# A change to a kernel

A Trainium2 kernel in Tile. Each change is traced through the code before it is run; then its result is given, and at the end why.

## The inputs

From the reference program:

~~~python
D_MODEL = 2048
BATCH = 1
SEQ = 256
DEPTH = 2
N_EVEN = (DEPTH + 1) // 2
N_ODD = DEPTH // 2
A_HEAD_DIM = 64
A_HEADS = D_MODEL // 128
A_KV_HEADS = A_HEADS // 8
A_WIDTH = A_HEADS * A_HEAD_DIM
A_KV_WIDTH = A_KV_HEADS * A_HEAD_DIM
WINDOW = 128
A_BLOCK = 128
ROPE_THETA = 10000.0
B_HEAD_DIM = 128
B_HEADS = (D_MODEL // 2) // B_HEAD_DIM
B_WIDTH = B_HEADS * B_HEAD_DIM
B_CHUNK = 16
LB_FLOOR = 1e-30
C_HEAD_DIM = 128
C_HEADS = D_MODEL // C_HEAD_DIM
C_WIDTH = C_HEADS * C_HEAD_DIM
C_BLOCK = 128
EVEN_SPLITS = [A_WIDTH, A_KV_WIDTH, A_KV_WIDTH, A_WIDTH, B_WIDTH, B_WIDTH, B_WIDTH, B_WIDTH]
EVEN_IN = sum(EVEN_SPLITS)
EVEN_MIX = A_WIDTH + B_WIDTH
ODD_IN = 4 * C_WIDTH
EPS = 1e-6
HEAD_DIM = 128
N_HEADS = D_MODEL // HEAD_DIM
BRANCH_WIDTH = N_HEADS * HEAD_DIM
DSWA_PATTERNS = ((128, 1), (512, 4), (2048, 16))
N_GROUPS = 3
DSWA_QBLOCK = 128
MOBA_BLOCK = 256
MOBA_TOPK = 3
MOBA_QCHUNK = 16
N_MIXERS = 2
N_A = (DEPTH + 1) // 2
N_B = DEPTH // 2
NEG = -1e30
def setup_inputs(seed=0):
    out = dict(first_inputs(seed))
    for name, value in second_inputs(seed + 1).items():
        if name != "x":
            out[name + "_2"] = value
    return out
def setup_inputs(seed=0):
    import zlib
    import numpy as np
    out = dict(_drawn_inputs(seed))
    spreads = {}
    factors = {'ln_even': 4.323,
     'q_norm_a': 8.0,
     'k_norm_a': 8.0,
     'sinks_a': 8.0,
     'g_norm_b': 6.285,
     'ln_odd': 5.235,
     'norm_w_2': 8.0,
     'mod_b_2': 5.685,
     'final_norm_w_2': 2.843}
    for name, (base, spread) in spreads.items():
        noise = np.random.default_rng([zlib.crc32(name.encode()), seed]).standard_normal(out[name].shape)
        drawn = base * np.exp(spread * noise) if base else spread * noise
        out[name] = __import__('jax').numpy.asarray(drawn.astype(out[name].dtype))
    for name, factor in factors.items():
        out[name] = (out[name] * factor).astype(out[name].dtype)
    return out
~~~

## The kernel

This version passes the check below. Parts that the changes do not touch are left out, as marked.

~~~python
from collections import deque
from contextlib import ExitStack
import numpy as np
import concourse.bass as bass
import concourse.tile as tile
from concourse import mybir
from concourse._compat import with_exitstack
F32 = mybir.dt.float32
F32R = mybir.dt.float32r
I32 = mybir.dt.int32
AF = mybir.ActivationFunctionType
ALU = mybir.AluOpType
AX = mybir.AxisListType
D = 2048
NT = 256
NKC = 16
EPS = 1e-6
NEG = -1e30
RAW_B, HI_B, LO_B = 4, 5, 4
PAGE_B, T2_B = 9, 10
C_ID, C_ONE, C_NONE, C_NU, C_LT, C_LE, C_LET, C_GTT, C_COS, C_SIN = (
    0, 128, 256, 384, 512, 640, 768, 896, 1024, 1088)
C_W = 1152
L_W = 1536
def _consts():
    i = np.arange(128)
    cp = np.zeros((128, C_W), np.float32)
# ... lines 28 to 45 left out
        same = (i[:, None] // (2 * m)) == (i[None, :] // (2 * m))
# ... lines 47 to 58 left out
    def __init__(self):
        self.hi = [None] * 4
        self.lo = [None] * 4
class Chunk:
    def __init__(self, w, c0, n, mode="x", bm=False, done=None, done_b=None, kind="in"):
        self.w, self.c0, self.n, self.mode, self.bm = w, c0, n, mode, bm
        self.done, self.done_b, self.kind = done, done_b, kind
        self.ps = None
        self.pieces = []
        self.started = set()
class Raw:
    def __init__(self, kind, src, k, n):
        self.kind, self.src, self.k, self.n = kind, src, k, n
        self.t = None
        self.left = 0
class Piece:
    def __init__(self, raw, k0, nk, n, kc0):
        self.raw, self.k0, self.nk, self.n, self.kc0 = raw, k0, nk, n, kc0
        self.hi = self.lo = None
class ModUnit:
    def __init__(self, raw, part, col, kg, j):
        self.raw, self.part, self.col, self.kg, self.j = raw, part, col, kg, j
@with_exitstack
def two_stacks_kernel(ctx: ExitStack, tc: tile.TileContext, A, out, layers="EODM"):
    nc = tc.nc
    V, S, G, PE = nc.vector, nc.scalar, nc.gpsimd, nc.tensor
    P = lambda **k: ctx.enter_context(tc.tile_pool(**k))
    p_c = P(name="c", bufs=1)
# ... lines 87 to 96 left out
    def page(n="pg"):
        return p_pg.tile([128, 1024], F32, tag="pg", name=n)
    def t2(n="t2"):
        return p_t2.tile([128, 512], F32, tag="t2", name=n)
    def sm(n="sm"):
        return p_sm.tile([128, 16], F32, tag="sm", name=n)
    def bank(n="bk"):
        return p_pb.tile([128, 512], F32, tag="b", name=n)
    def act32r(n):
        return p_act.tile([128, 4, 256], F32R, tag="a", name=n)
    def mm(o, l, r, start=True, stop=True, **k):
        PE.matmul(o, l, r, start=start, stop=stop, skip_group_check=True, **k)
    def tr(o, i):
        PE.transpose(o, i, ident)
    def act(o, i, f, **k):
        S.activation(o, i, f, **k)
    def tt(o, a, b, op):
        V.tensor_tensor(o, a, b, op=op)
    def ts(o, a, s1, s2, op0, op1=None):
        if op1 is None:
            V.tensor_scalar(o, a, s1, None, op0=op0)
        else:
            V.tensor_scalar(o, a, s1, s2, op0=op0, op1=op1)
    def stt(o, a, s, b, op0, op1):
        V.scalar_tensor_tensor(o, a, s, b, op0=op0, op1=op1)
    MUL, ADD, SUB, MAX, MIN = ALU.mult, ALU.add, ALU.subtract, ALU.max, ALU.min
    x = p_c.tile([128, 2, D], F32, name="x")
    cp = p_c.tile([128, C_W], F32, name="cp")
    mh = p_c.tile([128, 16], F32, name="mh")
    cs = p_c.tile([128, 16], F32, name="cs")
    ident = cp[:, C_ID:C_ID + 128]
    ones = cp[:, C_ONE:C_ONE + 128]
    pri, bg = deque(), deque()
    width = [2]
    def adv(g):
        try:
            next(g)
            return True
        except StopIteration:
            return False
    def pump(npri=1):
        for _ in range(npri):
            if pri and not adv(pri[0]):
                pri.popleft()
        for g in list(bg)[:width[0]]:
            if not adv(g):
                bg.remove(g)
    def flush_pri():
        while pri:
            if not adv(pri[0]):
                pri.popleft()
    def flush_until(cond, what):
        n = 0
        while not cond():
            pump()
            n += 1
            assert n < 4000, what
    units = deque()
    raws = deque()
    live_raw = [0]
    n_hi, n_lo = [0], [0]
    hi_ptr = deque()
    def dma_ahead():
        while raws and live_raw[0] < RAW_B:
            r = raws.popleft()
            r.t = p_raw.tile([128, 2048], F32, tag="r", name="raw")
            nc.sync.dma_start(r.t.rearrange("p (k n) -> p k n", n=r.n), r.src)
            live_raw[0] += 1
    def raw_done(r):
        r.left -= 1
        if r.left == 0:
            live_raw[0] -= 1
    def split_hi():
        while hi_ptr and n_hi[0] < HI_B and hi_ptr[0].raw.t is not None:
            p = hi_ptr.popleft()
            p.hi = p_hi.tile([128, 1024], F32R, tag="h", name="whi")
            act(p.hi, p.raw.t[:, p.k0 * p.n:(p.k0 + p.nk) * p.n], AF.Copy)
            n_hi[0] += 1
    def split_lo(maxmod=2):
        nm = 0
        while units:
            u = units[0]
            if u.raw.t is None:
                return
            if isinstance(u, ModUnit):
                if nm >= maxmod:
                    return
                nm += 1
                mod_unit(u)
            else:
                if n_lo[0] >= LO_B or u.hi is None:
                    return
                u.lo = p_lo.tile([128, 1024], F32R, tag="l", name="wlo")
                V.tensor_sub(u.lo, u.raw.t[:, u.k0 * u.n:(u.k0 + u.nk) * u.n], u.hi.bitcast(F32))
                n_lo[0] += 1
            units.popleft()
            raw_done(u.raw)
            dma_ahead()
    def ahead():
        split_hi()
        split_lo()
        dma_ahead()
        split_hi()
    def release(p):
        p.hi = p.lo = None
        n_hi[0] -= 1
        n_lo[0] -= 1
# ... lines 204 to 209 left out
        kc = u.kg * 4 + u.j
# ... lines 211 to 217 left out
    def mod_fin(key):
# ... lines 219 to 225 left out
        bk = bank("mb")
# ... lines 227 to 230 left out
        if col == 3:
# ... lines 232 to 242 left out
            dr = p_dr.tile([D], F32, name=f"mod{i}{p}")
            G.dma_start(dr.rearrange("(a b) -> a b", b=128), r[0:16, 0:128])
            mod_row[part] = dr
    def mod_units(parts):
# ... lines 247 to 257 left out
        return us
    def silu_gen(ps, dst, after=None):
        a = dst
        act(a, ps, AF.Abs)
        yield
        act(a, a, AF.Exp, scale=-1.0)
        yield
        act(a, a, AF.Ln, bias=1.0)
        yield
        stt(a, ps, 0.0, a, MIN, SUB)
        yield
        act(a, a, AF.Exp)
        yield
        tt(a, a, ps, MUL)
        if after is not None:
            after()
    def silu2_gen(ps, dst):
        act(dst, ps, AF.Tanh, scale=0.5)
        yield
        stt(dst, dst, 1.0, ps, ADD, MUL)
    class Norm:
        def __init__(self, s_src, sh_src=None):
            self.s_src, self.sh_src = s_src, sh_src
            self.ss = None
# ... lines 282 to 287 left out
            self.ht = Act()
        def prefetch(self, c0, n):
            t = t2("sb")
            G.dma_start(t[:, 0:n], self.s_src()[c0:c0 + n].partition_broadcast(128))
            self.sb[c0] = t
        def load_shift(self):
            if self.sh_src is not None:
                self.sh = [page("sh"), page("sh")]
                for k in range(2):
                    G.dma_start(self.sh[k], self.sh_src()[k * 1024:(k + 1) * 1024].partition_broadcast(128))
        def chunk(self, c0, n, bs, last=True):
            if self.ss is None:
                self.ss = sm("ss")
                V.memset(self.ss, 0.0)
            q = c0 // 512
            if self.xs[q] is None:
                self.xs[q] = p_act.tile([128, 2, 512], F32, tag="a", name="xs")
            o = c0 - q * 512
            for b in bs:
                j = t2("junk")
                act(j[:, 0:n], x[:, b, c0:c0 + n], AF.Square,
                    accum_out=self.ss[:, b * 8 + self.idx[b]:b * 8 + self.idx[b] + 1])
                self.idx[b] += 1
            sb = self.sb[c0]
            if len(bs) == 2:
                tt(self.xs[q][:, :, o:o + n], x[:, :, c0:c0 + n],
                   sb[:, None, 0:n].to_broadcast([128, 2, n]), MUL)
            else:
                b = bs[0]
                tt(self.xs[q][:, b, o:o + n], x[:, b, c0:c0 + n], sb[:, 0:n], MUL)
        def rstd(self, b):
            r = sm("rstd")
            V.tensor_reduce(r[:, 0:1], self.ss[:, b * 8:b * 8 + 8], axis=AX.X, op=ADD)
            ts(r[:, 0:1], r[:, 0:1], 1.0 / D, EPS, MUL, ADD)
            G.tensor_tensor(r[:, 1:2], r[:, 0:1], mh[:, 0:1], op=ALU.pow)
            self.r[b] = r[:, 1:2]
        def hq(self, b):
            self.h[b] = [page("h"), page("h")]
            for q in range(4):
                o = self.h[b][q // 2][:, (q % 2) * 512:(q % 2) * 512 + 512]
                if self.sh is not None:
                    stt(o, self.xs[q][:, b, :], self.r[b],
                        self.sh[q // 2][:, (q % 2) * 512:(q % 2) * 512 + 512], MUL, ADD)
                else:
                    ts(o, self.xs[q][:, b, :], self.r[b], None, MUL)
        def T(self, b, q, ht):
            if ht.hi[q] is None:
                ht.hi[q] = act32r("hhi")
                ht.lo[q] = act32r("hlo")
            src = self.h[b][q // 2]
            bk = bank("hT")
            for j in range(4):
                c = (q % 2) * 512 + j * 128
                tr(bk[:, j * 128:(j + 1) * 128], src[:, c:c + 128])
            bv = bk.rearrange("p (k t) -> p k t", k=4)
            hi = ht.hi[q][:, :, b * 128:(b + 1) * 128]
            act(hi, bv, AF.Copy)
            V.tensor_sub(ht.lo[q][:, :, b * 128:(b + 1) * 128], bv, hi.bitcast(F32))
    yt = [Act()]
    def yT_gen(pg, q, gate=None):
        Y = yt[0]
        yield
        while gate is not None and not gate():
            yield
        yield
        yv = pg.rearrange("p (b f) -> p b f", b=2)
        Y.hi[q] = hi = act32r("yhi")
        lo = act32r("ylo")
        for k2 in range(2):
            bk = bank("yT")
            for k in range(2):
                for b in range(2):
                    kc = k2 * 2 + k
                    tr(bk[:, (k * 2 + b) * 128:(k * 2 + b + 1) * 128], yv[:, b, kc * 128:(kc + 1) * 128])
            bv = bk.rearrange("p (k t) -> p k t", k=2)
            act(hi[:, k2 * 2:k2 * 2 + 2, :], bv, AF.Copy)
            V.tensor_sub(lo[:, k2 * 2:k2 * 2 + 2, :], bv, hi[:, k2 * 2:k2 * 2 + 2, :].bitcast(F32))
            yield
        Y.lo[q] = lo
    def v3(ps):
        return ps.rearrange("p (b f) -> p b f", b=2)
    def ev_T(ps, scale, dst):
        t = page("qk")
        act(t, ps, AF.Copy, scale=scale)
# ... lines 372 to 386 left out
    def ev_copy(ps, dst):
        t = page("v")
        act(t, ps, AF.Copy)
        dst.append(t.rearrange("p (b f) -> p b f", b=2))
        yield
    def ev_silu(ps, dst):
        t = page("sg")
        yield from silu_gen(ps, t)
        dst.append(t.rearrange("p (b f) -> p b f", b=2))
    def ev_silu2(ps, dst):
        t = page("sg")
        yield from silu2_gen(ps, t)
        dst.append(t.rearrange("p (b f) -> p b f", b=2))
    def layer_E():
        cl = p_c.tile([128, L_W], F32, tag="cl", name="cl")
        nc.sync.dma_start(cl, A["const_e"])
        W = A["w_in_even"][0]
        tb = p_pg.tile([128, 1024], F32, tag="pg", name="ropetab")
        ms = p_t2.tile([128, 512], F32, tag="t2", name="emisc")
# ... lines 406 to 417 left out
        G.dma_start(sinkb, A["sinks_a"][0].partition_broadcast(128))
        G.dma_start(gn, A["g_norm_b"][0].partition_broadcast(128))
        G.dma_start(lbt, A["lower_bounds"][0].rearrange("(h p) -> p h", p=128))
        cos = cp[:, C_COS:C_COS + 64].rearrange("p (b f) -> p b f", b=2)
        sin = cp[:, C_SIN:C_SIN + 64].rearrange("p (b f) -> p b f", b=2)
        tabs = []
        def setup():
            for k, (w, sc) in enumerate([(qw, 0.125), (kw, 1.0)]):
                Ct = tb[:, k * 256:k * 256 + 128].rearrange("p (b f) -> p b f", b=2)
                St = tb[:, k * 256 + 128:k * 256 + 256].rearrange("p (b f) -> p b f", b=2)
                w1 = w[:, None, 0:32].to_broadcast([128, 2, 32])
                w2 = w[:, None, 32:64].to_broadcast([128, 2, 32])
                stt(Ct[:, :, 0:32], cos, sc, w1, MUL, MUL)
                stt(Ct[:, :, 32:64], cos, sc, w2, MUL, MUL)
                stt(St[:, :, 0:32], sin, -sc, w2, MUL, MUL)
                stt(St[:, :, 32:64], sin, sc, w1, MUL, MUL)
                tabs.append((Ct, St))
            tt(lb, lbt, lbt, SUB)
            act(lb, lb, AF.Exp)
            V.reciprocal(colA, lb)
            tt(lb, lb, colA, MUL)
            tt(lb, lb, lb, SUB)
            ts(col1, lb, -1.0, 1.0, MUL, ADD)
            ts(colA, lb, 1e-30, None, MAX)
            tt(colk, lb, colA, SUB)
            act(colC, col1, AF.Ln)
            act(colA, colA, AF.Ln, scale=float(2.0 ** 60))
            ts(colA, colA, float(60 * np.log(2.0)), None, SUB)
            tt(colCA, colC, colA, SUB)
        st = {}
        def rope(src, H, tab, outp):
# ... lines 449 to 454 left out
            yield
            r = sm("rq")
            V.tensor_reduce(r[:, 0:2 * H], sq[:, 0:2 * n].rearrange("p (g d) -> p g d", d=64), axis=AX.X, op=ADD)
            ts(r[:, 0:2 * H], r[:, 0:2 * H], 1.0 / 64, EPS, MUL, ADD)
            r2 = sm("rq2")
            G.tensor_tensor(r2[:, 0:2 * H], r[:, 0:2 * H], mh[:, 0:2 * H], op=ALU.pow)
            yield
            q4 = sq[:, 0:2 * n].rearrange("p (b h d) -> p b h d", b=2, d=64)
            rb = r2[:, 0:2 * H].rearrange("p (b h) -> p b h", b=2)
            tt(q4, s4, rb[:, :, :, None].to_broadcast([128, 2, H, 64]), MUL)
            yield
            t = page("rt")
            t4 = t[:, 0:2 * n].rearrange("p (b h d) -> p b h d", b=2, d=64)
            bc = lambda a, w: a[:, :, None, :].to_broadcast([128, 2, H, w])
            tt(t4[:, :, :, 0:32], q4[:, :, :, 32:64], bc(St[:, :, 0:32], 32), MUL)
            tt(t4[:, :, :, 32:64], q4[:, :, :, 0:32], bc(St[:, :, 32:64], 32), MUL)
            yield
            tt(q4, q4, bc(Ct, 64), MUL)
            yield
            tt(outp, q4, t4, ADD)
        def ev_kv(ps):
            pv = v3(ps)
            st["v"] = va = t2("va").rearrange("p (b f) -> p b f", b=2)[:, :, 0:128]
            act(va, pv[:, :, 128:256], AF.Copy)
            kz = page("kz").rearrange("p (v z t) -> p v z t", v=2, z=2)
            G.memset(kz, 0.0)
            akr = t2("akr").rearrange("p (b v z d) -> p b v z d", b=2, v=2, z=2)
            yield from rope(pv[:, :, 0:128], 2, tabs[1], akr[:, :, :, 0, :])
            for b in range(2):
                V.tensor_copy(akr[:, b, :, 1, :], akr[:, b, :, 0, :])
            yield
            bk = bank("kT")
            for v in range(2):
                for b in range(2):
                    tr(bk[:, (v * 2 + b) * 128:(v * 2 + b + 1) * 128],
                       akr[:, b, v, :, :].rearrange("p z d -> p (z d)"))
            bv = bk.rearrange("p (v t) -> p v t", v=2)
            act(kz[0:64, :, 0, :], bv[0:64], AF.Copy)
            V.tensor_copy(kz[64:128, :, 1, :], bv[64:128])
            st["kz"] = kz
            yield
        def ev_q(ps, c):
            aqr = page("aqr")
            yield from rope(v3(ps), 8, tabs[0], aqr.rearrange("p (b h d) -> p b h d", b=2, d=64))
            yield
            yield
            qT = page("aqT").rearrange("p (k t) -> p k t", k=4)
            av = aqr.rearrange("p (b f) -> p b f", b=2)
            for b in range(2):
                bk = bank("aqT")
                for k in range(4):
                    tr(bk[:, k * 128:(k + 1) * 128], av[:, b, k * 128:(k + 1) * 128])
                act(qT[:, :, b * 128:(b + 1) * 128], bk.rearrange("p (k t) -> p k t", k=4), AF.Copy)
                yield
            st["q", c] = qT
        def ev_g(ps, c):
            t = page("ag")
            yield from silu_gen(ps, t)
            st["g", c] = t.rearrange("p (b f) -> p b f", b=2)
            st["y", c] = page("ya").rearrange("p (b f) -> p b f", b=2)
            st["ny", c] = 0
            for p in range(4):
                bg.append(pair(c, p))
        def pair(c, p):
            qT, kz, va, sg, y = st["q", c], st["kz"], st["v"], st["g", c], st["y", c]
            X, Yb = bank("X"), bank("Y")
            for b in range(2):
                mm(X[:, b * 256:(b + 1) * 256], qT[:, p, b * 128:(b + 1) * 128],
                   kz[:, c, :, b * 128:(b + 1) * 128])
            mm(Yb[:, 0:256], qT[:, p, 128:256], kz[:, c, :, 0:128])
            s = t2("s")
            G.memset(s[:, 0:256], NEG)
            act(s[:, 256:512], Yb[:, 0:256], AF.Copy)
            s4 = s.rearrange("p (g j) -> p g j", g=4)
            yield
            V.copy_predicated(s4, cp[:, None, C_LE:C_LE + 128].bitcast(I32).to_broadcast([128, 4, 128]),
                              X.rearrange("p (g j) -> p g j", g=4))
            m = sm("m")
            V.tensor_reduce(m[:, 0:4], s4, axis=AX.X, op=MAX)
            h0 = c * 8 + p * 2
            snk = sinkb[:, None, h0:h0 + 2].to_broadcast([128, 2, 2])
            m22 = m[:, 0:4].rearrange("p (b z) -> p b z", b=2)
            tt(m22, m22, snk, MAX)
            ts(m[:, 4:8], m[:, 0:4], -1.0, None, MUL)
            tt(m[:, 8:12].rearrange("p (b z) -> p b z", b=2), snk, m22, SUB)
            yield
            l = sm("l")
            for k in range(4):
                act(s4[:, k, :], s4[:, k, :], AF.Exp, bias=m[:, 4 + k:5 + k], accum_out=l[:, k:k + 1])
            act(l[:, 8:12], m[:, 8:12], AF.Exp)
            yield
            tt(l[:, 0:4], l[:, 0:4], l[:, 8:12], ADD)
            V.reciprocal(l[:, 4:8], l[:, 0:4])
            yield
            bk = bank("pT")
            for k in range(4):
                tr(bk[:, k * 128:(k + 1) * 128], s4[:, k, :])
            pT = page("pT")
            act(pT[:, 0:256], bk[:, 0:256], AF.Copy)
            b2 = bk[:, 256:512].rearrange("p (z i) -> p z i", z=2)
            for o, cm in ((256, C_LET), (512, C_GTT)):
                tt(pT[:, o:o + 256].rearrange("p (z i) -> p z i", z=2), b2,
                   cp[:, None, cm:cm + 128].to_broadcast([128, 2, 128]), MUL)
            yield
            yield
            ob = bank("oA")
            v0, v1 = va[:, 0, c * 64:c * 64 + 64], va[:, 1, c * 64:c * 64 + 64]
            for z in range(2):
                mm(ob[:, z * 64:z * 64 + 64], pT[:, z * 128:(z + 1) * 128], v0)
                mm(ob[:, 128 + z * 64:192 + z * 64], pT[:, 256 + z * 128:384 + z * 128], v1, stop=False)
                mm(ob[:, 128 + z * 64:192 + z * 64], pT[:, 512 + z * 128:640 + z * 128], v0, start=False)
            yield
            o = s
            tt(o[:, 0:256].rearrange("p (g d) -> p g d", g=4), ob[:, 0:256].rearrange("p (g d) -> p g d", g=4),
               l[:, 4:8, None].to_broadcast([128, 4, 64]), MUL)
            tt(y[:, :, p * 128:(p + 1) * 128], o[:, 0:256].rearrange("p (b f) -> p b f", b=2),
               sg[:, :, p * 128:(p + 1) * 128], MUL)
            st["ny", c] += 1
            if st["ny", c] == 4:
                bg.appendleft(yT_gen(st.pop(("y", c)).rearrange("p b f -> p (b f)"), c))
                st.pop(("q", c)), st.pop(("g", c))
        def ev_f(ps, hf):
            a, b1, n = page("fa"), page("fb"), page("fn")
            act(a, ps, AF.Abs)
            yield
            act(a, a, AF.Exp, scale=-1.0)
            yield
            act(a, a, AF.Ln, bias=1.0)
            yield
            stt(b1, ps, 0.0, a, MIN, SUB)
            stt(n, ps, 0.0, a, MAX, ADD)
            yield
            act(n, n, AF.Exp, scale=-1.0)
            for h in range(4):
                c = hf * 4 + h
                act(a[:, h * 256:(h + 1) * 256], b1[:, h * 256:(h + 1) * 256], AF.Abs, bias=colCA[:, c:c + 1])
            yield
            act(a, a, AF.Exp, scale=-1.0)
            for h in range(4):
                c = hf * 4 + h
                w = slice(h * 256, (h + 1) * 256)
                ts(n[:, w], n[:, w], col1[:, c:c + 1], colk[:, c:c + 1], MUL, ADD)
                ts(b1[:, w], b1[:, w], colC[:, c:c + 1], colA[:, c:c + 1], ADD, MAX)
            yield
            act(a, a, AF.Ln, bias=1.0)
            yield
            tt(b1, b1, a, ADD)
            st["lf", hf], st["k", hf] = b1, n
        def ev_bq(ps, hf):
            t = page("bq")
            yield from silu_gen(ps, t)
            st["bq", hf] = t
            bg.append(levels(hf))
        def ev_bi(ps, hf):
            t = page("bi")
            act(t, ps, AF.Copy)
            st["bi", hf] = t.rearrange("p (b f) -> p b f", b=2)
            yield
        def ev_bg(ps, hf):
            t = page("bg")
            yield from silu_gen(ps, t)
            t4 = t.rearrange("p (g d) -> p g d", d=128)
            tt(t4, t4, gn[:, None, :].to_broadcast([128, 8, 128]), MUL)
            st["bg", hf] = t.rearrange("p (b f) -> p b f", b=2)
        def levels(hf):
# ... lines 620 to 634 left out
            def expo(l):
                m = 1 << l
                E = page("E")
# ... lines 638 to 665 left out
            E = expo(0)
# ... lines 667 to 669 left out
            for l in range(1, 8):
# ... lines 671 to 674 left out
                E = En
# ... lines 676 to 695 left out
            yield
            r = sm("rB")
            for b in range(2):
                sq = t2("sqB")
                act(sq, os_[b], AF.Square)
                V.tensor_reduce(r[:, b * 4:b * 4 + 4], h4(sq), axis=AX.X, op=ADD)
            ts(r[:, 0:8], r[:, 0:8], 1.0 / 128, EPS, MUL, ADD)
            r2 = sm("rB2")
            G.tensor_tensor(r2[:, 0:8], r[:, 0:8], mh[:, 0:8], op=ALU.pow)
            while ("bg", hf) not in st:
                yield
            yield
            sg = st.pop(("bg", hf))
            y = page("yb")
            yv = y.rearrange("p (b f) -> p b f", b=2)
            for b in range(2):
                tt(h4(os_[b]), h4(os_[b]), r2[:, b * 4:b * 4 + 4, None].to_broadcast([128, 4, 128]), MUL)
                tt(yv[:, b, :], os_[b], sg[:, b, :], MUL)
            bg.appendleft(yT_gen(y, 2 + hf, gate=late))
            yield
        ch = []
        c = lambda c0, n, f, mode="x", bm=False: ch.append(Chunk(W, c0, n, mode, bm, done=f))
        c(1024, 256, lambda ps: pri.append(ev_kv(ps)), bm=True)
        for k in range(2):
            c(512 * k, 512, lambda ps, k=k: pri.append(ev_q(ps, k)))
            c(1280 + 512 * k, 512, lambda ps, k=k: pri.append(ev_g(ps, k)))
        for k in range(2):
            c(3328 + 512 * k, 512, lambda ps, k=k: pri.append(ev_f(ps, k)), "w")
            c(2304 + 512 * k, 512, lambda ps, k=k: pri.append(ev_bq(ps, k)), "w")
            c(4352 + 512 * k, 512, lambda ps, k=k: pri.append(ev_bi(ps, k)))
            c(5376 + 512 * k, 512, lambda ps, k=k: pri.append(ev_bg(ps, k)))
        return ch, setup
    def layer_O():
        W = A["w_in_odd"][0]
        def head(st, h):
            qT, kT, v, sg, y = st["q"][0], st["k"][0], st["v"][0], st["g"], st["y"]
            z = bank("z")
            mm(z[:, 0:256], kT[:, h, 0:128], qT[:, h, :])
            mm(z[:, 256:384], kT[:, h, 128:256], qT[:, h, 128:256])
            a = t2("oa")[:, 0:384]
            z = z[:, 0:384]
            act(a, z, AF.Abs)
            act(a, a, AF.Exp, scale=-1.0)
            act(a, a, AF.Ln, bias=1.0)
            yield
            nl = t2("onl")[:, 0:384]
            ls = t2("ols")[:, 0:384]
            stt(nl, z, 0.0, a, MAX, ADD)
            stt(ls, z, 0.0, a, MIN, SUB)
            dg = lambda t: t.rearrange("p (a b) -> p a b", b=128)[:, 0:3:2, :]
            lt = cp[:, None, C_LT:C_LT + 128].to_broadcast([128, 2, 128])
            tt(dg(nl), dg(nl), lt, MUL)
            yield
            yield
            rc = bank("rc")
            nu, no = cp[:, C_NU:C_NU + 128], cp[:, C_NONE:C_NONE + 128]
            mm(rc[:, 0:256], nu, nl[:, 0:256], stop=False)
            mm(rc[:, 128:256], no, nl[:, 256:384], start=False)
            mm(rc[:, 256:384], nu, nl[:, 256:384], start=False)
            tt(ls, ls, rc[:, 0:384], ADD)
            act(ls, ls, AF.Exp)
            yield
            tt(dg(ls), dg(ls), lt, MUL)
            yield
            yield
            while not st["g"]:
                yield
            o = bank("oO")
            vh = lambda b: v[:, b, h * 128:(h + 1) * 128]
            mm(o[:, 0:128], ls[:, 0:128], vh(0))
            mm(o[:, 128:256], ls[:, 128:256], vh(0), stop=False)
            mm(o[:, 128:256], ls[:, 256:384], vh(1), start=False)
            tt(y[:, :, h * 128:(h + 1) * 128], o[:, 0:256].rearrange("p (b f) -> p b f", b=2),
               st["g"][0][:, :, h * 128:(h + 1) * 128], MUL)
            st["n"] += 1
            if st["n"] == 4:
                bg.appendleft(yT_gen(st["yp"], st["i"], gate=late if st["i"] >= 2 else None))
                st.clear()
            yield
        def start(st):
            st["yp"] = page("yO")
            st["y"] = st["yp"].rearrange("p (b f) -> p b f", b=2)
            for h in range(4):
                bg.append(head(st, h))
        def then(gen, f):
            yield from gen
            f()
        ch = []
# ... lines 784 to 800 left out
    def layer_DM(which):
        W = A["a_w_in_2"][0] if which == "D" else A["b_w_in_2"][0]
        NG = 3 if which == "D" else 1
        cl_h = []
        def setup():
            if which == "D" or "D" not in layers:
                t = p_c.tile([128, L_W], F32, tag="cl", name="cld")
                nc.sync.dma_start(t, A["const_d"])
                cl_h.append(t)
                dm_const[:] = [t]
            else:
                cl_h.append(dm_const[0])
# ... lines 813 to 885 left out
        def then(gen, f):
            yield from gen
            f()
        ch = []
# ... lines 890 to 903 left out
    late_flag = [False]
    def late():
        return late_flag[0]
    def out_chunks(w, gate, nxt):
        ch = []
        for c0, n in ((0, 512), (512, 512), (1024, 512), (1536, 256), (1792, 256)):
            bm = c0 == 1792
            def evac(ps, bs, c0=c0, n=n, bm=bm):
                pv = v3(ps)[:, :, 0:n]
                gb = gates.pop(c0) if gate is not None and bs[-1] == 1 else gates.get(c0)
                if gate is not None:
                    if len(bs) == 2:
                        tmp = page("gx").rearrange("p (b f) -> p b f", b=2)[:, :, 0:n]
                        tt(tmp, pv, gb[:, None, 0:n].to_broadcast([128, 2, n]), MUL)
                        yield
                        tt(x[:, :, c0:c0 + n], x[:, :, c0:c0 + n], tmp, ADD)
                    else:
                        b = bs[0]
                        tmp = t2("gx")[:, 0:n]
                        tt(tmp, pv[:, b, :], gb[:, 0:n], MUL)
                        tt(x[:, b, c0:c0 + n], x[:, b, c0:c0 + n], tmp, ADD)
                else:
                    if len(bs) == 2:
                        tt(x[:, :, c0:c0 + n], x[:, :, c0:c0 + n], pv, ADD)
                    else:
                        b = bs[0]
                        tt(x[:, b, c0:c0 + n], x[:, b, c0:c0 + n], pv[:, b, :], ADD)
                if not bm:
                    yield
                nxt.chunk(c0, n, bs)
                if bm:
                    nxt.rstd(bs[0])
                    if final[0]:
                        store(nxt, bs[0])
                    else:
                        nxt.hq(bs[0])
            k = Chunk(w, c0, n, "x", bm, kind="out")
            k.evac = evac
            if bm:
                def done_b(ps, b, evac=evac):
                    flush_pri()
                    for _ in evac(ps, [b]):
                        pass
                k.done_b = done_b
                k.done = lambda ps: None
            else:
                k.done = lambda ps, evac=evac: pri.append(evac(ps, [0, 1]))
            ch.append(k)
        return ch
    final = [False]
    gates = {}
    def store(nn, b):
        ov = out[0].rearrange("(b p) f -> p b f", p=128)
        for q in range(4):
            o = t2("fo")
            ts(o, nn.xs[q][:, b, :], nn.r[b], None, MUL)
            nc.sync.dma_start(ov[:, b, q * 512:(q + 1) * 512], o)
    def make_pieces(c):
        wv = c.w.rearrange("(k p) n -> p k n", p=128)
        rk = 4 if c.n == 512 else 8
        for r0 in range(0, NKC, rk):
            r = Raw("w", wv[:, r0:r0 + rk, c.c0:c.c0 + c.n], rk, c.n)
            r.left = 2
            for j in range(2):
                c.pieces.append(Piece(r, j * rk // 2, rk // 2, c.n, r0 + j * rk // 2))
        return c.pieces
    lay = {"E": layer_E, "O": layer_O, "D": lambda: layer_DM("D"), "M": lambda: layer_DM("M")}
    row = lambda k: (lambda: mod_row[k])
    norm_of = {
        "E": lambda: Norm(lambda: A["ln_even"][0]),
        "O": lambda: Norm(lambda: A["ln_odd"][0]),
        "D": lambda: Norm(row((0, 1)), row((0, 0))),
# ... lines 976 to 978 left out
    w_out = {"E": A["w_out_even"][0], "O": A["w_out_odd"][0], "D": A["a_w_out_2"][0], "M": A["b_w_out_2"][0]}
    gate_of = {"E": None, "O": None, "D": (0, 2), "M": (1, 2)}
    mods = {"E": [(0, 1)], "O": [(0, 0)], "D": [(0, 2), (1, 1), (1, 0)], "M": [(1, 2)]}
    with tc.manual_schedule():
        S.preload_act_table_set("natural_log_exp_and_others")
        V.memset(mh, -0.5)
        norm = norm_of[layers[0]]()
        nc.sync.dma_start(cp, A["const_p"])
        xv = A["x"][0].rearrange("(b p) f -> p b f", p=128)
        for b in range(2):
            for k in range(2):
                nc.sync.dma_start(x[:, b, k * 1024:(k + 1) * 1024], xv[:, b, k * 1024:(k + 1) * 1024])
        for c0 in range(0, D, 512):
            norm.prefetch(c0, 512)
        G.dma_start(cs, A["c_2"][0].rearrange("(p k) -> p k", k=16))
        plans = []
        norms = [norm] + [norm_of[l]() for l in layers[1:]] + [norm_of["F"]()]
        for li, l in enumerate(layers):
            ch, setup = lay[l]()
            oc = out_chunks(w_out[l], gate_of[l], norms[li + 1])
            ws = []
            for c in ch:
                ws += make_pieces(c)
            mu = mod_units(mods[l]) if set(layers) & set("DM") else []
            seq, k = [], 0
            span = max(1, len(ws) - 16)
            for j, p in enumerate(ws):
                seq.append(p)
                while k < len(mu) and 16 + k * (span - 16) / len(mu) <= j:
                    seq.append(mu[k])
                    k += 1
            seq += mu[k:]
            po = [make_pieces(c) for c in oc]
            oseq = po[0][:6] + po[1][:6] + po[0][6:] + po[1][6:] + po[2] + po[3] + po[4]
            seq += oseq
            plans.append((l, ch, setup, oc, po))
            seen = set()
            for u in seq:
                units.append(u)
                if isinstance(u, Piece):
                    hi_ptr.append(u)
                if id(u.raw) not in seen:
                    seen.add(id(u.raw))
                    raws.append(u.raw)
        e1, e2 = sm("c1"), sm("c2")
        act(e1, cs, AF.Abs)
        act(e1, e1, AF.Exp, scale=-1.0)
        act(e1, e1, AF.Ln, bias=1.0)
        stt(e2, cs, 0.0, e1, MIN, SUB)
        act(e2, e2, AF.Exp)
        tt(cs, cs, e2, MUL)
        dma_ahead()
        for b in range(2):
            for c0 in range(0, D, 512):
                norm.chunk(c0, 512, [b])
            norm.rstd(b)
            norm.hq(b)
        norm.sb.clear()
        ahead()
        ht = Act()
        def mm_step(c, p, bs, act_, kcs=None):
            flush_until(lambda: (split_hi(), split_lo(), dma_ahead(), p.lo is not None)[-1], "split")
            if c.ps is None:
                c.ps = c.join.ps if getattr(c, "join", None) is not None else \
                    p_ps.tile([128, 1024], F32, tag="m", name="ps")
                c.off = 256 if getattr(c, "join", None) is not None else 0
            hi = p.hi.rearrange("p (k n) -> p k n", n=p.n)
            lo = p.lo.rearrange("p (k n) -> p k n", n=p.n)
            for k in range(p.nk):
                kc = p.kc0 + k
                ah, al = act_.hi[kc // 4][:, kc % 4, :], act_.lo[kc // 4][:, kc % 4, :]
                if c.mode == "x":
                    pv = c.ps.rearrange("p (b f) -> p b f", b=2)
                    for b in bs:
                        o = pv[:, b, c.off:c.off + c.n]
                        w = slice(b * 128, (b + 1) * 128)
                        st_ = kc == 0
                        mm(o, ah[:, w], hi[:, k, :], start=st_, stop=False)
                        mm(o, ah[:, w], lo[:, k, :], start=False, stop=False)
                        mm(o, al[:, w], hi[:, k, :], start=False, stop=kc == NKC - 1)
                else:
                    pv = c.ps.rearrange("p (f t) -> p f t", f=4)
                    for f in range(4):
                        w = slice(f * 128, (f + 1) * 128)
                        st_ = kc == 0 and f % 2 == 0
                        mm(pv[:, f, :], hi[:, k, w], ah, start=st_, stop=False)
                        mm(pv[:, f, :], hi[:, k, w], al, start=False, stop=False)
                        mm(pv[:, f, :], lo[:, k, w], ah, start=False, stop=kc == NKC - 1)
        for li, (l, ch, setup, oc, po) in enumerate(plans):
            norm, nxt = norms[li], norms[li + 1]
            width[0] = 3 if l == "E" else 2
            yt[0] = Act()
            late_flag[0] = False
            if setup is not None:
                setup()
            for ci, c in enumerate(ch):
                if c.bm:
                    ht = norm.ht
                    if li == 0:
                        for q in range(3):
                            norm.T(0, q, ht)
                    hooks = {(0, 0): [(0, 3)], (0, 3): [(1, 0)], (1, 0): [(1, 1)], (1, 1): [(1, 2)], (1, 2): [(1, 3)]}
                    for b in range(2):
                        for j, p in enumerate(c.pieces):
                            for tb_, tq in hooks.get((b, j), []):
                                norm.T(tb_, tq, ht)
                            mm_step(c, p, [b], ht)
                            if b == 1:
                                release(p)
                            ahead()
                            pump()
                    norm.h.clear()
                    norm.sh = None
                    norm.xs = None
                else:
                    for j, p in enumerate(c.pieces):
                        mm_step(c, p, [0, 1], ht)
                        release(p)
                        if ci == len(ch) - 1:
                            q = p.kc0 // 4
                            if p.kc0 + p.nk == (q + 1) * 4:
                                ht.hi[q] = ht.lo[q] = None
                                if q == 1:
                                    late_flag[0] = True
                        ahead()
                        pump()
                c.done(c.ps)
                c.ps = None if getattr(ch[min(ci + 1, len(ch) - 1)], "join", None) is not c else c.ps
            for c in ch:
                c.ps = None
            late_flag[0] = True
            final[0] = li == len(plans) - 1
            nxt_loaded = set()
            def prefetch(c):
                if gate_of[l] is not None:
                    t = t2("gate")
                    G.dma_start(t[:, 0:c.n], mod_row[gate_of[l]][c.c0:c.c0 + c.n].partition_broadcast(128))
                    gates[c.c0] = t
                nxt.prefetch(c.c0, c.n)
            def need(q):
                flush_until(lambda: yt[0].lo[q] is not None, f"y{q}")
            def run(c, ps_, bs=(0, 1), rel=True):
                for p in ps_:
                    need(p.kc0 // 4)
                    mm_step(c, p, bs, yt[0])
                    if rel:
                        release(p)
                    ahead()
                    pump()
            prefetch(oc[0])
            prefetch(oc[1])
            run(oc[0], po[0][:6])
            run(oc[1], po[1][:6])
            run(oc[0], po[0][6:])
            oc[0].done(oc[0].ps)
            oc[0].ps = None
            prefetch(oc[2])
            run(oc[1], po[1][6:])
            oc[1].done(oc[1].ps)
            oc[1].ps = None
            prefetch(oc[3])
            flush_until(lambda: not bg, "bg")
            run(oc[2], po[2])
            oc[2].done(oc[2].ps)
            oc[2].ps = None
            prefetch(oc[4])
            nxt.load_shift()
            run(oc[3], po[3])
            oc[3].done(oc[3].ps)
            oc[3].ps = None
            run(oc[4], po[4], [0], rel=False)
            oc[4].done_b(oc[4].ps, 0)
            for q in range(4):
                run(oc[4], po[4][q:q + 1], [1])
                yt[0].hi[q] = yt[0].lo[q] = None
                if q > 0 and not final[0]:
                    nxt.T(0, q - 1, nxt.ht)
            oc[4].done_b(oc[4].ps, 1)
            oc[4].ps = None
            nxt.sb.clear()
            gates.clear()
_INS = ['x', 'ln_even', 'w_in_even', 'q_norm_a', 'k_norm_a', 'sinks_a', 'lower_bounds', 'g_norm_b', 'w_out_even',
        'ln_odd', 'w_in_odd', 'w_out_odd', 'c_2', 'norm_w_2', 'mod_w_2', 'mod_b_2', 'a_w_in_2', 'a_w_out_2',
        'b_w_in_2', 'b_w_out_2', 'final_norm_w_2']
def kernel(**inputs):
    import concourse.bacc as _bacc
    import concourse.tile as _tile
    from concourse import mybir as _mybir
    from concourse.bass_utils import run_bass_kernel_spmd as _run
    nc = _bacc.Bacc("TRN2", target_bir_lowering=False, num_devices=1)
    arrays, aps = {}, {}
    src = {n: np.ascontiguousarray(inputs[n]) for n in _INS}
    src["const_p"], src["const_e"], src["const_d"] = _consts()
    for name, a in src.items():
        arrays[f"in_{name}_dram"] = a
        aps[name] = nc.dram_tensor(f"in_{name}_dram", a.shape, _mybir.dt.from_np(a.dtype), kind="ExternalInput").ap()
    o = nc.dram_tensor("out_0_dram", (1, NT, D), F32, kind="ExternalOutput").ap()
# ... lines 1176 to 1180 left out
~~~

## The check

Each version is built for the chip and then run in the instruction-level simulator with its race detector on. The run must end, and the outputs must be finite and agree with the reference within bounds. A version can fail by a data race, a semaphore race, a deadlock, NaN or inf, wrong values, a read of memory that it has not written, or a refusal by the build. The simulator fills memory that was never written with NaN and refuses most reads of bytes that still belong to an earlier tile. Tile gives a tile its slot at its first write; tiles of one tag take their slots in the order in which the code first writes them, while other ready work may be reordered; a deadlock over slots is found when the kernel is built.

## Change 1, to the kernel above

~~~diff
--- before.py
+++ after.py
@@ -124,6 +124,7 @@
     cp = p_c.tile([128, C_W], F32, name="cp")
     mh = p_c.tile([128, 16], F32, name="mh")
     cs = p_c.tile([128, 16], F32, name="cs")
+    x1 = p_c.tile([1, 128], F32, name="x1")
     ident = cp[:, C_ID:C_ID + 128]
     ones = cp[:, C_ONE:C_ONE + 128]
     pri, bg = deque(), deque()
@@ -156,8 +157,8 @@
     live_raw = [0]
     n_hi, n_lo = [0], [0]
     hi_ptr = deque()
-    def dma_ahead():
-        while raws and live_raw[0] < RAW_B:
+    def dma_ahead(most=RAW_B):
+        while raws and live_raw[0] < most:
             r = raws.popleft()
             r.t = p_raw.tile([128, 2048], F32, tag="r", name="raw")
             nc.sync.dma_start(r.t.rearrange("p (k n) -> p k n", n=r.n), r.src)
@@ -421,7 +422,7 @@
         cos = cp[:, C_COS:C_COS + 64].rearrange("p (b f) -> p b f", b=2)
         sin = cp[:, C_SIN:C_SIN + 64].rearrange("p (b f) -> p b f", b=2)
         tabs = []
-        def setup():
+        def prepare():
             for k, (w, sc) in enumerate([(qw, 0.125), (kw, 1.0)]):
                 Ct = tb[:, k * 256:k * 256 + 128].rearrange("p (b f) -> p b f", b=2)
                 St = tb[:, k * 256 + 128:k * 256 + 256].rearrange("p (b f) -> p b f", b=2)
@@ -473,6 +474,8 @@
             yield
             tt(outp, q4, t4, ADD)
         def ev_kv(ps):
+            prepare()
+            yield
             pv = v3(ps)
             st["v"] = va = t2("va").rearrange("p (b f) -> p b f", b=2)[:, :, 0:128]
             act(va, pv[:, :, 128:256], AF.Copy)
@@ -507,16 +510,20 @@
                 act(qT[:, :, b * 128:(b + 1) * 128], bk.rearrange("p (k t) -> p k t", k=4), AF.Copy)
                 yield
             st["q", c] = qT
-        def ev_g(ps, c):
-            t = page("ag")
-            yield from silu_gen(ps, t)
-            st["g", c] = t.rearrange("p (b f) -> p b f", b=2)
             st["y", c] = page("ya").rearrange("p (b f) -> p b f", b=2)
             st["ny", c] = 0
             for p in range(4):
                 bg.append(pair(c, p))
+        def ev_g(ps, c):
+            t = page("ag")
+            yield from silu_gen(ps, t)
+            while st["ny", c] < 4:
+                yield
+            y = st.pop(("y", c)).rearrange("p b f -> p (b f)")
+            tt(y, y, t, MUL)
+            bg.appendleft(yT_gen(y, c, gate=late))
         def pair(c, p):
-            qT, kz, va, sg, y = st["q", c], st["kz"], st["v"], st["g", c], st["y", c]
+            qT, kz, va, y = st["q", c], st["kz"], st["v"], st["y", c]
             X, Yb = bank("X"), bank("Y")
             for b in range(2):
                 mm(X[:, b * 256:(b + 1) * 256], qT[:, p, b * 128:(b + 1) * 128],
@@ -564,15 +571,13 @@
                 mm(ob[:, 128 + z * 64:192 + z * 64], pT[:, 256 + z * 128:384 + z * 128], v1, stop=False)
                 mm(ob[:, 128 + z * 64:192 + z * 64], pT[:, 512 + z * 128:640 + z * 128], v0, start=False)
             yield
-            o = s
-            tt(o[:, 0:256].rearrange("p (g d) -> p g d", g=4), ob[:, 0:256].rearrange("p (g d) -> p g d", g=4),
-               l[:, 4:8, None].to_broadcast([128, 4, 64]), MUL)
-            tt(y[:, :, p * 128:(p + 1) * 128], o[:, 0:256].rearrange("p (b f) -> p b f", b=2),
-               sg[:, :, p * 128:(p + 1) * 128], MUL)
+            for b in range(2):
+                tt(y[:, b, p * 128:(p + 1) * 128].rearrange("p (z d) -> p z d", z=2),
+                   ob[:, b * 128:(b + 1) * 128].rearrange("p (z d) -> p z d", z=2),
+                   l[:, 4 + 2 * b:6 + 2 * b, None].to_broadcast([128, 2, 64]), MUL)
             st["ny", c] += 1
             if st["ny", c] == 4:
-                bg.appendleft(yT_gen(st.pop(("y", c)).rearrange("p b f -> p (b f)"), c))
-                st.pop(("q", c)), st.pop(("g", c))
+                st.pop(("q", c))
         def ev_f(ps, hf):
             a, b1, n = page("fa"), page("fb"), page("fn")
             act(a, ps, AF.Abs)
@@ -711,20 +716,21 @@
             for b in range(2):
                 tt(h4(os_[b]), h4(os_[b]), r2[:, b * 4:b * 4 + 4, None].to_broadcast([128, 4, 128]), MUL)
                 tt(yv[:, b, :], os_[b], sg[:, b, :], MUL)
-            bg.appendleft(yT_gen(y, 2 + hf, gate=late))
+            bg.appendleft(yT_gen(y, 2 + hf, gate=None))
             yield
         ch = []
         c = lambda c0, n, f, mode="x", bm=False: ch.append(Chunk(W, c0, n, mode, bm, done=f))
         c(1024, 256, lambda ps: pri.append(ev_kv(ps)), bm=True)
-        for k in range(2):
-            c(512 * k, 512, lambda ps, k=k: pri.append(ev_q(ps, k)))
-            c(1280 + 512 * k, 512, lambda ps, k=k: pri.append(ev_g(ps, k)))
         for k in range(2):
             c(3328 + 512 * k, 512, lambda ps, k=k: pri.append(ev_f(ps, k)), "w")
             c(2304 + 512 * k, 512, lambda ps, k=k: pri.append(ev_bq(ps, k)), "w")
             c(4352 + 512 * k, 512, lambda ps, k=k: pri.append(ev_bi(ps, k)))
             c(5376 + 512 * k, 512, lambda ps, k=k: pri.append(ev_bg(ps, k)))
-        return ch, setup
+        for k in range(2):
+            c(512 * k, 512, lambda ps, k=k: pri.append(ev_q(ps, k)))
+        for k in range(2):
+            c(1280 + 512 * k, 512, lambda ps, k=k: pri.append(ev_g(ps, k)))
+        return ch, None
     def layer_O():
         W = A["w_in_odd"][0]
         def head(st, h):
@@ -958,14 +964,17 @@
             o = t2("fo")
             ts(o, nn.xs[q][:, b, :], nn.r[b], None, MUL)
             nc.sync.dma_start(ov[:, b, q * 512:(q + 1) * 512], o)
-    def make_pieces(c):
+    korder = {"E": (2, 3, 0, 1), "O": (0, 1, 2, 3), "D": (0, 1, 2, 3), "M": (0, 1, 2, 3)}
+    def make_pieces(c, order=(0, 1, 2, 3)):
         wv = c.w.rearrange("(k p) n -> p k n", p=128)
         rk = 4 if c.n == 512 else 8
-        for r0 in range(0, NKC, rk):
+        starts = [q * 4 for q in order] if rk == 4 else [order[0] // 2 * 8, order[2] // 2 * 8]
+        for r0 in starts:
             r = Raw("w", wv[:, r0:r0 + rk, c.c0:c.c0 + c.n], rk, c.n)
             r.left = 2
             for j in range(2):
                 c.pieces.append(Piece(r, j * rk // 2, rk // 2, c.n, r0 + j * rk // 2))
+        c.k_first, c.k_last = c.pieces[0].kc0, c.pieces[-1].kc0 + c.pieces[-1].nk - 1
         return c.pieces
     lay = {"E": layer_E, "O": layer_O, "D": lambda: layer_DM("D"), "M": lambda: layer_DM("M")}
     row = lambda k: (lambda: mod_row[k])
@@ -982,17 +991,12 @@
     with tc.manual_schedule():
         S.preload_act_table_set("natural_log_exp_and_others")
         V.memset(mh, -0.5)
-        norm = norm_of[layers[0]]()
-        nc.sync.dma_start(cp, A["const_p"])
         xv = A["x"][0].rearrange("(b p) f -> p b f", p=128)
-        for b in range(2):
+        def load_x(b):
             for k in range(2):
                 nc.sync.dma_start(x[:, b, k * 1024:(k + 1) * 1024], xv[:, b, k * 1024:(k + 1) * 1024])
-        for c0 in range(0, D, 512):
-            norm.prefetch(c0, 512)
-        G.dma_start(cs, A["c_2"][0].rearrange("(p k) -> p k", k=16))
         plans = []
-        norms = [norm] + [norm_of[l]() for l in layers[1:]] + [norm_of["F"]()]
+        norms = [norm_of[l]() for l in layers] + [norm_of["F"]()]
         for li, l in enumerate(layers):
             ch, setup = lay[l]()
             oc = out_chunks(w_out[l], gate_of[l], norms[li + 1])
@@ -1008,7 +1012,7 @@
                     seq.append(mu[k])
                     k += 1
             seq += mu[k:]
-            po = [make_pieces(c) for c in oc]
+            po = [make_pieces(c, korder[l]) for c in oc]
             oseq = po[0][:6] + po[1][:6] + po[0][6:] + po[1][6:] + po[2] + po[3] + po[4]
             seq += oseq
             plans.append((l, ch, setup, oc, po))
@@ -1020,22 +1024,41 @@
                 if id(u.raw) not in seen:
                     seen.add(id(u.raw))
                     raws.append(u.raw)
-        e1, e2 = sm("c1"), sm("c2")
-        act(e1, cs, AF.Abs)
-        act(e1, e1, AF.Exp, scale=-1.0)
-        act(e1, e1, AF.Ln, bias=1.0)
-        stt(e2, cs, 0.0, e1, MIN, SUB)
-        act(e2, e2, AF.Exp)
-        tt(cs, cs, e2, MUL)
+        def silu_c():
+            G.dma_start(cs, A["c_2"][0].rearrange("(p k) -> p k", k=16))
+            yield
+            e1, e2 = sm("c1"), sm("c2")
+            act(e1, cs, AF.Abs)
+            act(e1, e1, AF.Exp, scale=-1.0)
+            act(e1, e1, AF.Ln, bias=1.0)
+            yield
+            stt(e2, cs, 0.0, e1, MIN, SUB)
+            act(e2, e2, AF.Exp)
+            yield
+            tt(cs, cs, e2, MUL)
+        norm = norms[0]
+        lnr = [page("lnr"), page("lnr")]
+        for k in range(2):
+            S.dma_start(lnr[k][0:1, :], norm.s_src()[k * 1024:(k + 1) * 1024].unsqueeze(0))
+        load_x(0)
+        nc.sync.dma_start(cp, A["const_p"])
+        dma_ahead(1)
+        load_x(1)
         dma_ahead()
+        V.memset(x1, 1.0)
+        for q in range(4):
+            norm.sb[q * 512] = bk = bank("lnb")
+            mm(bk, x1, lnr[q // 2][0:1, (q % 2) * 512:(q % 2) * 512 + 512])
         for b in range(2):
             for c0 in range(0, D, 512):
                 norm.chunk(c0, 512, [b])
             norm.rstd(b)
             norm.hq(b)
+            if b == 0:
+                split_hi()
+                split_lo()
         norm.sb.clear()
-        ahead()
-        ht = Act()
+        del lnr
         def mm_step(c, p, bs, act_, kcs=None):
             flush_until(lambda: (split_hi(), split_lo(), dma_ahead(), p.lo is not None)[-1], "split")
             if c.ps is None:
@@ -1052,18 +1075,18 @@
                     for b in bs:
                         o = pv[:, b, c.off:c.off + c.n]
                         w = slice(b * 128, (b + 1) * 128)
-                        st_ = kc == 0
+                        st_ = kc == c.k_first
                         mm(o, ah[:, w], hi[:, k, :], start=st_, stop=False)
                         mm(o, ah[:, w], lo[:, k, :], start=False, stop=False)
-                        mm(o, al[:, w], hi[:, k, :], start=False, stop=kc == NKC - 1)
+                        mm(o, al[:, w], hi[:, k, :], start=False, stop=kc == c.k_last)
                 else:
                     pv = c.ps.rearrange("p (f t) -> p f t", f=4)
                     for f in range(4):
                         w = slice(f * 128, (f + 1) * 128)
-                        st_ = kc == 0 and f % 2 == 0
+                        st_ = kc == c.k_first and f % 2 == 0
                         mm(pv[:, f, :], hi[:, k, w], ah, start=st_, stop=False)
                         mm(pv[:, f, :], hi[:, k, w], al, start=False, stop=False)
-                        mm(pv[:, f, :], lo[:, k, w], ah, start=False, stop=kc == NKC - 1)
+                        mm(pv[:, f, :], lo[:, k, w], ah, start=False, stop=kc == c.k_last)
         for li, (l, ch, setup, oc, po) in enumerate(plans):
             norm, nxt = norms[li], norms[li + 1]
             width[0] = 3 if l == "E" else 2
@@ -1103,6 +1126,8 @@
                         ahead()
                         pump()
                 c.done(c.ps)
+                if li == 0 and ci == 0:
+                    pri.append(silu_c())
                 c.ps = None if getattr(ch[min(ci + 1, len(ch) - 1)], "join", None) is not c else c.ps
             for c in ch:
                 c.ps = None
@@ -1150,7 +1175,8 @@
             oc[4].done_b(oc[4].ps, 0)
             for q in range(4):
                 run(oc[4], po[4][q:q + 1], [1])
-                yt[0].hi[q] = yt[0].lo[q] = None
+                yq = korder[l][q]
+                yt[0].hi[yq] = yt[0].lo[yq] = None
                 if q > 0 and not final[0]:
                     nxt.T(0, q - 1, nxt.ht)
             oc[4].done_b(oc[4].ps, 1)
~~~

### Trace

1. The diff in order.
   - New tile `x1` [1,128] in `p_c`.
   - `dma_ahead(most=RAW_B)`.
   - Layer E's `setup` becomes `prepare`, called first in `ev_kv` and followed by a new `yield`.
   - `ev_q` now makes the `ya` page and appends the pairs. `ev_g` waits for four pairs, multiplies by the gate and queues `yT_gen` with `gate=late`.
   - `pair` drops the gate and writes `y` straight from PSUM.
   - `levels` queues its `yT_gen` ungated.
   - Chunk order is now kv, B chunks, q0, q1, g0, g1; `None` replaces `setup`.
   - `make_pieces` takes an order and sets `k_first` and `k_last`; `korder["E"]` is (2,3,0,1).
   - The `ln_even` row is loaded into two `lnr` pages and broadcast by K=1 matmuls into four `b` banks.
   - The load and silu of `cs` move into a generator `silu_c`, put on `pri` after chunk 0.
   - `ahead()` and `ht = Act()` before the loop go.
   - The last loop clears `yt` by `korder`.

2. `x1` and the broadcast. `mm(bk, x1, lnr[q // 2][0:1, ...])` has K=1, M=128, N=512 fp32, which is one bank. `V.memset(x1, 1.0)` precedes it, and the `S.dma_start` loads fill row 0 of both pages. The product is 1·row in every partition. `chunk` with `[b]` then does `tt(xs, x, sb[:, 0:n])` with one PSUM input on VectorE; the Trainium skill's PSUM page allows at most one tensor input from PSUM. Legal.

3. Are four `b` banks alive at once too many? Bank q=0 is read again for b=1 after bank q=3 is read for b=0, so four are needed. The pool's `bufs` lies in left-out lines 87 to 96, so this stays open. Does the Python name `bk` pin the last bank? `pair` keeps `X`, `Yb`, `bk` and `ob` as names in up to three running generators, twelve banks against eight in PSUM, and that version passes. A live name therefore does not hold a slot.

4. `korder` arithmetic. For n=512 the starts are 8, 12, 0, 4, with pieces of nk=2: kc0 = 8,10,12,14,0,2,4,6, so `k_first`=8 and `k_last`=7. For n=256 the starts are `order[0] // 2 * 8` = 8 and `order[2] // 2 * 8` = 0, with pieces of nk=4: 8, 12, 0, 4. `po[4][q]` then has kc0//4 = 2,3,0,1, equal to `korder`, so the right `yt` entries are cleared. `start` falls on the first matmul issued, and both weights and activations are indexed by the same `kc`. Correct for the other layers too, where `k_first`=0 and `k_last`=15.

5. The tail: does oc[1] need a PSUM page still held by `ev_g(1)`? `need(0)` at oc[0]'s fifth piece runs until `ev_g(0)` ends in some pump n and y0 is ready in pump n+4. `ev_g(1)` steps in pumps n+1 to n+6, the last two after pieces 4 and 5, so its last read of `ps` is emitted before oc[1]'s first matmul. In `ev_g`, `st["ny", c]` exists because `ev_q` sits earlier on `pri`.

6. The pair's arithmetic. Columns b·128 + z·64 of `ob` are scaled by `l[:, 4+2b : 6+2b]`, matching the old group index g = 2b+z. The gate multiply on the whole page `y` with `t` uses the same (b f) layout. Sound.

7. Page slots. `tb` and `kz` now live through the B chunks, because `ev_q` comes after them. `levels` is largely left out, so the peak against `PAGE_B` = 9 cannot be formed.

8. `prepare` and the startup. It runs first in `ev_kv`, so `tabs`, `colA` and the rest are written before `rope` and `ev_f`. `ht` is set by `ht = norm.ht` in the bm chunk. The removed `ahead()` is replaced by `split_hi()` and `split_lo()` under `if b == 0:` in the startup loop.

9. `cs`: who writes it before its first read? Formerly the DMA and the silu were emitted before the loop. The writes are now `G.dma_start(cs, ...)` in the first step of `silu_c`, with `tt(cs, cs, e2, MUL)` in the fourth. The visible consumer path is `mod_unit(u)`, called in `split_lo`. Its body is left out apart from `kc = u.kg * 4 + u.j`, a column index that fits the 16 columns of `cs`; no printed line outside the silu reads `cs`.

10. When is the first `mod_unit` emitted? Layer E has one 4-piece chunk and twelve 8-piece chunks, so `len(ws)`=100 and `span`=84. The test `16 + k * ... <= j` places mu[0] right after piece 16. `LO_B`=4 lets `split_lo` reach piece index (released + 3). Chunk 0 releases pieces 0–3 and reaches index 7. f0 releases 4–11 and reaches 15. The release of piece 12, the first of bq0, lets index 16 split. `split_lo` loops on in the same call and meets mu[0]. Its raw is loaded: with r0–r7 done, the four live raws are r8, the mod raw and the next two. `HI_B`=5 already gives piece 16 its hi. So `mod_unit` is emitted in the `ahead()` of bq0's piece 0, before that piece's `pump()`.

11. How far is `pri` by then? `c.done` appends `ev_kv`, then `pri.append(silu_c())`. f0 gives exactly 8 pumps; `flush_until` adds none, since every `lo` is ready four ahead. The steps of `ev_kv` are:
    - 1, `prepare`;
    - 2, `va`, `kz` and `rope` to its first printed yield;
    - 3, pow;
    - 4, scale;
    - 5, `t4`;
    - 6, cos multiply;
    - 7, sum and copies;
    - 8, `kT` and `kz`.

    The ninth call ends it. Hidden yields could only lengthen this. After 8 pumps `silu_c` has not started; its DMA is emitted in pump 10 and the final multiply in pump 13.

12. Does anything close the gap? Dependencies follow emission order, so a read emitted before the write does not wait for it. No `flush_pri` stands between the chunks. `cs` is a fresh `p_c` tile with no other writer in the printed lines. The first modulation unit would read `cs` before any instruction writes it.

13. Weighing. The early read of `cs` follows from counts that hold on every schedule; only the body of `mod_unit` is unseen, and it can hardly avoid the silu of `c_2`. NaN in the modulation row would be the same fault seen later. Page slots and the bank count are open possibilities only. The forecast is a read of never-written memory.

Verdict before the run: it reads memory that it has not written, or goes out of bounds (chance of passing: 14 in 100).

### Result

The version deadlocked.

~~~text
DeadlockException: Deadlock detected!
Tile ps_922 (needed by I-923, InstMatmult from kernel.py::108) is waiting for a slot of tag 'm' of pool 'ps' (bufs=2); all of that tag's slots are held by ps_384, ps_664.
Tile whi_935 (needed by I-936, InstActivation from kernel.py::112) is waiting for a slot of tag 'h' of pool 'whi' (bufs=5); all of that tag's slots are held by whi_784, whi_817, whi_849, whi_884, whi_914.
Tile wlo_937 (needed by I-938, InstTensorTensor from kernel.py::191) is waiting for a slot of tag 'l' of pool 'wlo' (bufs=4); all of that tag's slots are held by wlo_819, wlo_851, wlo_886, wlo_916.
Tile raw_940 (needed by I-941, InstDMACopy from kernel.py::164) is waiting for a slot of tag 'r' of pool 'raw' (bufs=4); all of that tag's slots are held by raw_723, raw_822, raw_853, raw_918.
If the tiles on a line above must be live at the same time, raise bufs= for their tag or give some of them another tag.
  line 1202, in kernel: with _tile.TileContext(nc) as tc:
~~~

## Trying a fix

`ps_922` waits on both slots of tag 'm', held by `ps_384` and `ps_664`. By the spacing of the numbers these are likely bi0, f0 and bq0. `ev_kv` takes nine pumps and `silu_c` four, so `ev_f(0)` starts in pump 14. Its last PSUM reads, the two `stt` lines of its fourth call, come in pump 17, but bi0's first matmul is emitted after pump 16. The line `pri.append(silu_c())` set it off. At the tail, `ev_g(0)` can likewise read its page in pump 98 of the layer, while oc[0] may start after pump 96. A repair must finish older evacuations before a page is taken; `mm_step` covers every place. On `bg`, `silu_c` also writes `cs` before steps 9 to 12's read.

~~~diff
--- before.py
+++ after.py
@@ -1063,4 +1063,6 @@
             flush_until(lambda: (split_hi(), split_lo(), dma_ahead(), p.lo is not None)[-1], "split")
             if c.ps is None:
+                if l == "E":
+                    flush_until(lambda: len(pri) < 2, "ps")
                 c.ps = c.join.ps if getattr(c, "join", None) is not None else \
                     p_ps.tile([128, 1024], F32, tag="m", name="ps")
@@ -1128,5 +1130,5 @@
                 c.done(c.ps)
                 if li == 0 and ci == 0:
-                    pri.append(silu_c())
+                    bg.append(silu_c())
                 c.ps = None if getattr(ch[min(ci + 1, len(ch) - 1)], "join", None) is not c else c.ps
             for c in ch:
~~~

With `silu_c` on `bg`, `cs` is final in pump 4, before the first modulation unit. The wait leaves at most one evacuation behind each new page, and `ev_g(1)` gets six pumps before oc[1] takes its slot. Extra pumps advance `bg` too, so `ev_g(0)` can finish. The main risk is a fault hidden so far: `tb` and `kz` now stay live through the B chunks, and the nine pages may not suffice beside the largely unseen `levels`. Chance of passing: 57 in 100.

The patched version passed the check.

The run confirms that the two edits together remove the deadlock and that no `cs` fault shows; neither hunk ran alone, and nothing ran on a chip. The patch cures the fault. "A repair must finish older evacuations" is too strong: their last `ps` reads suffice, so oc[0] now waits for `ev_g(0)`'s pairs too. "`mm_step` covers every place" holds for layer E only; other layers stay unguarded. The tail case is a count, untested. All these pump counts start after chunk 0, not with the layer, and they take the left-out lines 449 to 454 of `rope` to hold no yield. Without the new `yield` in `ev_kv` the `stt` lines would land in pump 16, in time, so `pri.append(silu_c())` set the fault off only together with that yield.

## Why change 1 failed

The rule comes from Tile: a tile's slot is freed when all its accessors have finished. An evacuation's last PSUM read must therefore not stand behind work that waits for the matmul that takes its slot; emitting the read before that matmul is the plain way to ensure this. The report fits engines that keep the order of their streams here: it names one blocked instruction each for TensorE, ScalarE, VectorE and SP.

The cycle closes on VectorE; the ScalarE split waits for the same matmuls. Before pump 17, `ahead()` emits the next weight split, whose slots only the waiting matmuls free. The `stt` lines sit behind that split's subtraction.

Before the change, `setup()` ran outside `ev_kv` and the silu was emitted before the loop, so neither took steps in `pri`. With `silu_c` on `bg`, `ev_f` starts in pump 10 and its `stt` lines land in pump 13. By this count either edit cures this instance.

On a chip. The build stops while the instructions are being ordered, so no program exists and nothing reaches a chip.

The trace in hindsight. Step 11 had nearly every number, but used them only for `cs` and never asked when `ev_f`, queued behind, reaches `stt(n, ps, 0.0, a, MAX, ADD)`. Four more calls, set against the 16 pumps before bi0's first matmul, would have shown it.

Step 5 asked the right question about a held PSUM page, but only at the tail, for `ev_g(1)`. Two `m` pages of two banks beside the four live `b` banks of step 3 fill the eight PSUM banks, so if those four fit, tag `m` has at most two slots.

Step 13 made the early `cs` read its forecast, which was wrong about how the version fails, and left slots as open possibilities only; the build stopped before any run, so that suspicion was not tested. In the patched version `silu_c` takes its four steps in f0's first four pumps, before the first modulation unit, so that order of events is gone. The page slots of step 7 held in the patched version.

To carry over. When a change adds a generator or a yield to a queue that advances one head per step, count the steps until each queued evacuation makes its last read of its tile, and compare with the first write of the next tile in that slot. If the read is emitted later, ask whether anything ahead of it on its engine waits for that write.
